# A change to a kernel

A Trainium2 kernel in raw Bass. Each change is traced through the code before it is run; then its result is given, and at the end why.

## The inputs

From the reference program:

~~~python
D_MODEL = 1024
BATCH = 1
SEQ = 256
DEPTH = 2
DEC_BATCH = 8
DEC_SEQ = 4
PAST_LEN = 256
PAGE_SIZE = 128
N_HEADS = 8
HEAD_DIM = D_MODEL // N_HEADS
IDX_HEADS = 8
IDX_DIM = 64
IDX_TOPK = 256
IDX_QBLOCK = 64
ATTN_SCALE = HEAD_DIM ** -0.5
ATTN_SPLITS = (N_HEADS * HEAD_DIM,
               2 * N_HEADS * HEAD_DIM,
               3 * N_HEADS * HEAD_DIM,
               3 * N_HEADS * HEAD_DIM + IDX_HEADS * IDX_DIM,
               3 * N_HEADS * HEAD_DIM + IDX_HEADS * IDX_DIM + IDX_DIM)
ATTN_IN = 3 * N_HEADS * HEAD_DIM + IDX_HEADS * IDX_DIM + IDX_DIM + IDX_HEADS
GM_CHUNK = 128
GM_WIDTH = D_MODEL
GM_GROUPS = 8
GM_GROUP_DIM = GM_WIDTH // GM_GROUPS
D_FF = 2816
N_EXPERTS = 8
TOP_K_EXPERTS = 2
D_FF_EXPERT = 3584
N_ATTN_LAYERS = (DEPTH + 1) // 2
N_GMLP_LAYERS = DEPTH // 2
EPS = 1e-6
NEG = -1e30
kernel_name = 'dsa_gmlp_hybrid_step'
~~~

The reference program's inputs, by name, type and shape:

~~~text
x_prompt: float32 [1, 256, 1024]
x_sample: float32 [8, 4, 1024]
cache_k: float32 [1, 20, 128, 8, 128]
cache_v: float32 [1, 20, 128, 8, 128]
cache_kidx: float32 [1, 20, 128, 64]
page_table: int32 [8, 2]
norm_mix: float32 [2, 1024]
norm_ffn: float32 [2, 1024]
attn_w_in: float32 [1, 1024, 3656]
attn_g_q: float32 [1, 128]
attn_g_k: float32 [1, 128]
attn_g_kidx: float32 [1, 64]
attn_w_out: float32 [1, 1024, 1024]
gm_w_in: float32 [1, 1024, 2048]
gm_ln_g: float32 [1, 1024]
gm_ln_b: float32 [1, 1024]
gm_w_s: float32 [1, 8, 128, 128]
gm_b_s: float32 [1, 8, 128]
gm_w_out: float32 [1, 1024, 1024]
ffn_w_gate: float32 [1, 1024, 2816]
ffn_w_up: float32 [1, 1024, 2816]
ffn_w_down: float32 [1, 2816, 1024]
moe_w_router: float32 [1, 1024, 8]
moe_w_gate: float32 [1, 8, 1024, 3584]
moe_w_up: float32 [1, 8, 1024, 3584]
moe_w_down: float32 [1, 8, 3584, 1024]
~~~

## The kernel

This version passes the check below. Parts that the changes do not touch are left out, as marked.

~~~python
import itertools
from contextlib import ExitStack
import concourse.bass as bass
from concourse import mybir
from concourse.alu_op_type import AluOpType as ALU
F32 = mybir.dt.float32
F32R = mybir.dt.float32r
I32 = mybir.dt.int32
ACT = mybir.ActivationFunctionType
AX = mybir.AxisListType
P = 128
D = 1024
KD = D // P
NP = 256
NSEQ, TS = 8, 4
NS = NSEQ * TS
T = NP + NS
ROWS = [P, P, NS]
H, HD = 8, 128
# ... lines 20 to 26 left out
E = 8
CH = 512
NCH = DFE // CH
SLOT = KD * CH
RING = 7
EPS = 1e-6
NEG = -1e30
MARK = -3e38
MARKED = -2e38
SCALE = HD ** -0.5
MAXBLK = (T + P - 1) // P
ITEMS = E * MAXBLK
FAR = 1000.0
V_AT = 11
QU = 4
WRING = 4
NV = 5
WD = 3
GATE, UP, DOWN = range(3)
HALF = SLOT // 2
# ... lines 47 to 50 left out
PRO = [(GATE, 0), (UP, 0)]
PER_ITEM = len(BODY)
HI = 2 * PER_ITEM
HPRO = 2 * len(PRO)
NH = 3
U0 = 2 * RING
class Bank:
    def __init__(self, banks, full, freed):
        self.banks, self.full_sem, self.freed_sem = banks, full, freed
        self.order, self.index = [], {}
    def add(self, name, consumer):
        self.index[name] = len(self.order)
        self.order.append(consumer)
    def ap(self, name):
        return self.banks[self.index[name] % len(self.banks)]
    def full(self, name):
        return self.full_sem, self.index[name] + 1
    def freed(self, name):
        n = self.index[name]
        who = self.order[n]
        return self.freed_sem[who], self.order[:n + 1].count(who)
    def free_sem(self, name):
        return self.freed_sem[self.order[self.index[name]]]
    def room(self, engine, name):
        n = self.index[name] - len(self.banks)
        if n >= 0:
            who = self.order[n]
            engine.wait_ge(self.freed_sem[who], self.order[:n + 1].count(who))
def build(nc, a, out):
    ctx = ExitStack()
    def sem(name):
        return ctx.enter_context(nc.semaphore(name))
    def sb(name, shape, dt=F32, stack=None):
        return (stack or ctx).enter_context(nc.sbuf_tensor(name, shape, dt))
    def both(name, shape, stack=None):
        with ExitStack() as under:
            bits12 = sb(name + "_r", shape, F32R, stack=under)
        return sb(name, shape, stack=stack), bits12
# ... lines 89 to 101 left out
    under = ExitStack()
# ... lines 103 to 105 left out
    iota = sb("iota", [P, P])
# ... lines 107 to 114 left out
    rt = sb("rt", [P, T], stack=trunk)
# ... lines 116 to 119 left out
    under = ExitStack()
# ... lines 121 to 125 left out
    small = sb("small", [35, P], stack=early)
# ... lines 127 to 150 left out
    under = ExitStack()
# ... lines 152 to 154 left out
    under = ExitStack()
# ... lines 156 to 169 left out
    under = ExitStack()
# ... lines 171 to 198 left out
    gm.close()
    dense.close()
    trunk.close()
    moe = ExitStack()
    wqh = sb("wqh", [P, NH, HALF], F32R, stack=moe)
    assert NH * HALF >= 2 * KD * T + 1024
    htok = sb("htok", [P, 5, D], F32R, stack=moe)
    sel = sb("sel", [P, 3, E], stack=moe)
    slot_of = sb("slot_of", [P, 3, ITEMS + 1], stack=moe)
    comb = sb("comb", [P, 3, ITEMS + 1], stack=moe)
# ... lines 209 to 216 stand in the diff
    route = ExitStack()
    lg = sb("lg", [P, 3, 2 * E], stack=route)
    wk = sb("wk", [P, 3, 2 * E], stack=route)
    r8 = sb("r8", [P, 3, 8], stack=route)
    l8 = sb("l8", [P, 3, 8], stack=route)
    ex = sb("ex", [P, 3, E], stack=route)
# ... lines 223 to 235 stand in the diff
    router_only.close()
    wql = sb("wql", [P, NH, HALF], F32R, stack=moe)
    empty = sb("empty", [P, ITEMS, 2], I32, stack=moe)
    entry = sb("entry", [P, 3, 2, 2], I32, stack=moe)
# ... lines 240 to 242 left out
    first = sb("first", [P, 3, E], stack=moe)
# ... lines 244 to 246 left out
    ss = sb("ss", [P, 2, 4], stack=moe)
    rtok = sb("rtok", [P, 4], stack=moe)
# ... lines 249 to 252 left out
    banks = [ctx.enter_context(nc.psum_tensor(f"bank{i}", [P, 512], F32)) for i in range(8)]
    a_full, a_act, a_dve = sem("a_full"), sem("a_act"), sem("a_dve")
    b_full, b_act, b_dve = sem("b_full"), sem("b_act"), sem("b_dve")
    A = Bank(banks[0:6], a_full, {"act": a_act, "dve": a_dve})
    B = Bank(banks[6:8], b_full, {"act": b_act, "dve": b_dve})
    w_in = [sem(f"w_in{i}") for i in range(RING)]
    x_in = [sem(f"x_in{i}") for i in range(3)]
    par_in, pt_in, kip_in, gm_in, wr_in, ws_in = (sem(n) for n in
        ("par_in", "pt_in", "kip_in", "gm_in", "wr_in", "ws_in"))
    const, zeros, chain, achain, pchain = (sem(n) for n in ("const", "zeros", "chain", "achain", "pchain"))
    sq_act, sq_dve, root, h_ready = (sem(n) for n in ("sq_act", "sq_dve", "root", "h_ready"))
    par_ok, kisq_ok, kiroot, kiT_ok, kip2_ok, kieps_ok = (sem(n) for n in ("par_ok", "kisq_ok", "kiroot", "kiT_ok", "kip2_ok", "kieps_ok"))
    hg_ready = sem("hg_ready")
    score_ok, masked, smask_ok, selw_ok = (sem(n) for n in ("score_ok", "masked", "smask_ok", "selw_ok"))
    qsq, qroot, qk_ok = (sem(n) for n in ("qsq", "qroot", "qk_ok"))
    neg_ok, exp_ok, p_ok = (sem(n) for n in ("neg_ok", "exp_ok", "p_ok"))
    kt_free, part_used = sem("kt_free"), sem("part_used")
    v_head, v_tail, v_used, o_used = (sem(n) for n in ("v_head", "v_tail", "v_used", "o_used"))
    pair_ok, stat_zero, stat_head = (sem(n) for n in ("pair_ok", "stat_zero", "stat_head"))
    qz_ok = sem("qz_ok")
    stored, kv_stored = sem("stored"), sem("kv_stored")
    ln_ok, lnroot, ws_ok, wsS_ok = (sem(n) for n in ("ln_ok", "lnroot", "ws_ok", "wsS_ok"))
    mk_ok, mix_ok, ln_bad = (sem(n) for n in ("mk_ok", "mix_ok", "ln_bad"))
    moe_zero, neg_m1, ex_ok, sel_ok, items_ok = (sem(n) for n in ("moe_zero", "neg_m1", "ex_ok", "sel_ok", "items_ok"))
    d_head, d_tail, p_tail, d_used = (sem(n) for n in ("d_head", "d_tail", "p_tail", "d_used"))
    h_head, h_tail, hh_head, hh_tail = (sem(n) for n in ("h_head", "h_tail", "hh_head", "hh_tail"))
# ... lines 279 to 291 stand in the diff
    gathers, scatters, looks = sem("gathers"), sem("scatters"), sem("looks")
    heTh_ok, xgh_ok, hoh_ok, yh_ok = (sem(n) for n in ("heTh_ok", "xgh_ok", "hoh_ok", "yh_ok"))
    sg_ok, he_ok, heT_ok, xg_ok, pickT_ok, y_ok, pick_ok, sc_ok = (sem(n) for n in
        ("sg_ok", "he_ok", "heT_ok", "xg_ok", "pickT_ok", "y_ok", "pick_ok", "sc_ok"))
# ... lines 296 to 327 left out
    for half in range(2):
# ... lines 329 to 331 left out
        for half in range(2):
# ... lines 333 to 368 left out
    for half in range(2):
# ... lines 370 to 381 left out
        if m == 5:
            for t in range(3):
                A.add(("xo", t, 0), "act")
    B.add("rtT", "dve")
# ... lines 386 to 396 stand in the diff
        return ring[slot][:, 0:KD * n].rearrange("p (k f) -> p k f", k=KD)
    w_att, w_o = a["attn_w_in"][0], a["attn_w_out"][0]
    w_fg, w_fu, w_fd = a["ffn_w_gate"][0], a["ffn_w_up"][0], a["ffn_w_down"][0]
    w_gi, w_go = a["gm_w_in"][0], a["gm_w_out"][0]
# ... lines 401 to 412 left out
        last = min(4 * i + 3, NFB - 1)
        stream += [(("fg", i), A.full(("fg", last))), (("fu", i), A.full(("fu", last)))]
    for half in range(2):
        for part in range(3):
# ... lines 417 to 431 left out
    for half in range(2):
# ... lines 433 to 436 left out
    for half in range(2):
        for part in range(3):
            quarters += [(("fd", half, part), "rows", q) for q in range(min(8, NFB - 8 * part) // 2)]
    for half in range(2):
# ... lines 441 to 459 left out
    def value_page(n, ring=ring):
        return ring[slot["vp", n // 4]][:, D * (n % 4):D * (n % 4) + D]
    def value_heads(n):
        return vh[:, (2, 0, 1, 3, 4)[n % NV], :]
    def of_pair(g, pg, e, part, bank=None):
# ... lines 465 to 469 left out
    def expert_slot(g):
        return (N0 + g) % RING
    def arrival(i, g):
# ... lines 473 to 479 stand in the diff
        if m < 2:
            return htok[:, 2 * low + m, :]
        return htok[NS * low:NS * low + NS, 4, :]
    def half_of(g, h, ring=ring):
        return ring[expert_slot(g)][:, HALF * h:HALF * h + HALF]
    def place(kind, c, h=1):
        return 2 * BODY.index((kind, c)) + h
    def after_half(i, p):
        return q_used, i * HI + (U0 + HPRO + p + 1)
# ... lines 489 to 509 left out
    N_STORED = 0
# ... lines 511 to 515 left out
    def _(sp):
        sp.dma_start(pt_i[0:1, :], a["page_table"].rearrange("(o b) n -> o (b n)", o=1)).then_inc(pt_in, 16)
        for m in range(1, 3):
            src = x_prompt[P * m:P * m + P, :] if m < 2 else x_sample
            sp.dma_start(xin[0:ROWS[m], m, :], src).then_inc(x_in[m], 16)
        for n, (name, _) in enumerate(stream):
# ... lines 522 to 552 left out
            elif name[0] in ("kp", "vp"):
                for j in range(2 * PAGES):
                    pg = sp.value_load(pt_i[0:1, 4 * name[1] + j:4 * name[1] + j + 1], min_val=0, max_val=n_pool - 1)
                    src = cache[name[0]][bass.ds(pg, 1), :, :].rearrange("o s c -> (o s) c")
# ... lines 557 to 563 left out
            elif name[0] == "fd":
                _, half, part = name
                k = min(8, NFB - 8 * part)
                src = w_fd[1024 * part:1024 * part + P * k, CH * half:CH * half + CH]
# ... lines 568 to 574 left out
        def expert_tile(e, g, kind, c):
            s, got = expert_slot(g), w_in[expert_slot(g)]
            if kind != DOWN:
                w = a["moe_w_gate" if kind == GATE else "moe_w_up"][0]
                src = w[bass.ds(e, 1), :, CH * c:CH * c + CH].rearrange("o (k p) f -> p (o k) f", p=P)
# ... lines 580 to 592 left out
        last_item = sp.value_load(cnt_i[0:1, 0:1], min_val=E - 1, max_val=ITEMS - 1)
# ... lines 594 to 602 left out
    def _(pool):
        done = [0]
        def link(ins):
            done[0] += 1
            ins.then_inc(pchain, 1)
            pool.wait_ge(pchain, done[0])
# ... lines 609 to 612 left out
        def select(t, op, fill, base, pattern, cm):
            return nc.gpsimd.affine_select(out=t, in_=t, compare_op=op, fill=fill, base=base, pattern=pattern,
                                           channel_multiplier=cm)
# ... lines 616 to 654 left out
        select(sc1[:], ALU.is_ge, NEG, P, [[-1, NP]], 1).then_inc(masked, 1)
# ... lines 656 to 658 left out
        for part in range(2):
# ... lines 660 to 663 left out
        pool.wait_ge(stored, 16 * 3)
# ... lines 665 to 667 left out
        select(wsT[:], ALU.is_ge, 0.0, 0, [[0, 8], [1, P]], -1).then_inc(ws_ok, 1)
        memsets((upper[:], 1.0))
        select(upper[:], ALU.is_ge, 0.0, -1, [[1, P]], -1)
        nc.gpsimd.iota(iota[:], [[1, P]], base=0, channel_multiplier=0, allow_small_or_imprecise_dtypes=True)
# ... lines 672 to 685 stand in the diff
        link(last)
        for q in range(4):
# ... lines 688 to 694 stand in the diff
                last = nc.gpsimd.tensor_scalar(slot_of[0:r, m, E * blk:E * blk + E], pos[0:r, m, :], -FAR - P * blk, None, ALU.add)
        link(last)
        nc.gpsimd.tensor_copy(slot_of[NS:2 * NS, 2, E:ITEMS], slot_of[0:NS, 2, E:ITEMS]).then_inc(late_ok, 1)
        pool.wait_ge(hoh_ok, 6)
        for m in range(3):
            pool.dma_start(x_rows[P * m + P:P * m + P + ROWS[m], :], token_rows(m, 0).bitcast(F32)).then_inc(x_set, 16)
        pool.dma_start(x_rows[0:P, :], token_rows(0, 0).bitcast(F32)).then_inc(xg_in, 16)
        pool.wait_ge(*A.freed(("ho", 2, 1)))
        pool.wait_ge(x_set, 16 * 3)
        for m in range(3):
            pool.dma_start(x_rows[P * m + P:P * m + P + ROWS[m], :], token_rows(m, 1).bitcast(F32), accum_op=ALU.add)\
# ... lines 706 to 710 left out
        pool.wait_ge(late_ok, 1)
# ... lines 712 to 732 left out
        parts = mine[:].rearrange("p m c k e -> p (m c k) e")
# ... lines 734 to 738 left out
        for m in range(3):
            for choice in range(2):
                pool.sem_inc(looks, 1)
                pool.indirect_dma_start(
                    out=slot_rows, in_=entry[0:ROWS[m], m, choice, :], in_offset=None,
                    out_offset=bass.IndirectOffsetOnAxis(ap=row_at[0:ROWS[m], m, choice:choice + 1], axis=0))\
                    .then_inc(table_in, 16)
        pool.wait_ge(x_set, 16 * 6)
        pool.wait_ge(xg_in, 16)
        pool.wait_ge(z_set, 16 * 3)
        pool.wait_ge(z_in, 16)
# ... lines 750 to 755 stand in the diff
            pool.dma_start(dst[:], slots_of_item[bass.ds(item, 1), :, :].rearrange("o p c -> (o p) c"))\
                .then_inc(landed, 16)
        with pool.Fori(0, last_item) as i:
# ... lines 759 to 761 left out
            pool.wait_ge(ga_full, i * 2 + 2)
            pool.sem_inc(gathers, 1)
            pool.indirect_dma_start(out=xgr[:], out_offset=None, in_=x_rows,
                                    in_offset=bass.IndirectOffsetOnAxis(ap=slots_from[:, 0:1], axis=0)).then_inc(xg_in, 16)
# ... lines 766 to 773 left out
        pool.wait_ge(z_in, last_item * 16 + 16)
# ... lines 775 to 778 left out
    def _(act):
        nonlocal N_STORED
        done = [0]
        def link(ins):
            done[0] += 1
            ins.then_inc(achain, 1)
            act.wait_ge(achain, done[0])
        def copy(dst, src):
            return nc.scalar.activation(dst, src, ACT.Copy)
# ... lines 788 to 792 left out
        def heads_before(stop):
            while split[0] < stop:
                n = split[0]
                act.wait_ge(*arrived_at[quarters[n][0]])
                ahead, first = (WRING, 0) if n < F0 else (WD, F0)
# ... lines 798 to 801 left out
        def h_heads(ready, seen, src=hL):
# ... lines 803 to 999 left out
        nc.scalar.activation(rk[0:NS, 2:3], sums[0:NS, T + 2 * E:T + 2 * E + 1], ACT.Sqrt, bias=epst[0:NS, 0:1],
                             scale=1.0 / D)
        nc.scalar.activation(rt[:], sums[:, 0:T], ACT.Sqrt, bias=epst[:, 0:1], scale=1.0 / D).then_inc(b_act, 1)
        for half in range(2):
            heads_before(GV0 + QU * half + QU + WD)
            for m in range(3):
# ... lines 1006 to 1008 left out
                nc.scalar.activation(gv[0:r, m, CH * half:CH * half + CH], A.ap(("gv", m, half))[0:r, :], ACT.Gelu,
                                     scale=rk[0:r, m:m + 1]).then_inc(a_act, 1)
        for q in range(2):
            act.wait_ge(*A.full(("wst", q)))
            copy(wsT[:, 4 * q:4 * q + 4, :], A.ap(("wst", q))[:].rearrange("p (g i) -> p g i", g=4)).then_inc(a_act, 1)
        act.wait_ge(ln_ok, 1)
        nc.scalar.activation(mv[:, 0:2, 2:3], mv[:, 0:2, 1:2], ACT.Sqrt, bias=epst[:, 0:1])
        nc.scalar.activation(mv[0:NS, 2, 2:3], mv[0:NS, 2, 1:2], ACT.Sqrt, bias=epst[0:NS, 0:1]).then_inc(lnroot, 1)
        for c in range(KD):
            heads_before(GU0 + c + 1 + WD)
            act.wait_ge(*A.freed(("gu", c)))
            nc.scalar.activation(gu[:, c, :], gu[:, c, :], ACT.Gelu).then_inc(gelu_ok, 1)
# ... lines 1021 to 1026 stand in the diff
            nc.scalar.activation(out, A.ap(("xo", m, half))[0:r, :], ACT.Square,
                                 accum_out=ss[0:r, half, m:m + 1]).then_inc(ss_ok, 1)
        def take_xtok(m, half):
            r = ROWS[m]
            copy(xtok[0:r, m, CH * half:CH * half + CH], A.ap(("xo", m, half))[0:r, :]).then_inc(a_act, 1)
        nc.scalar.activation(rtok[0:1, 3:4], epst[0:1, 0:1], ACT.Sqrt)
# ... lines 1033 to 1038 stand in the diff
                for t in range(3):
# ... lines 1040 to 1092 stand in the diff
        act.wait_ge(items_ok, 1)
        last_item = act.value_load(cnt_i[0:1, 0:1], min_val=E - 1, max_val=ITEMS - 1)
        def act_body(i, tiles):
            halves = 2 * len(tiles)
            last = tiles is LAST
            for p in range(3, halves if last else halves + 3):
                head(i, HPRO + p)
# ... lines 1100 to 1107 left out
                if p == TURN_PICK + 2 and last:
                    act.wait_ge(pg_full, 1)
                    copy(pickT[:, 0:T], banks[7][:, 0:T]).then_inc(pickT_ok, 1)
                if p in TAKE and not last:
                    half = TAKE[p]
                    act.wait_ge(*after_half(i, place(UP, NCH - 1, half)))
                    act.wait_ge(ga_full, i * 2 + (half + 3))
# ... lines 1115 to 1119 left out
            for half in range(2):
# ... lines 1121 to 1127 left out
                else:
                    nc.scalar.activation(ysb[:, part], banks[4 + half][:], ACT.Copy,
                                         scale=slots_to[:, 1:2].bitcast(F32))\
# ... lines 1131 to 1140 left out
    def _(dve):
        v = nc.vector
        done = [0]
        def link(ins):
            done[0] += 1
            ins.then_inc(chain, 1)
            dve.wait_ge(chain, done[0])
# ... lines 1148 to 1292 left out
        for name, dst in (("v", tok), ("kt", ktok)):
# ... lines 1294 to 1297 left out
        def softmax_in(u, rows, nh, w, bank, mask, freed=a_dve):
# ... lines 1299 to 1402 left out
        for half in range(2):
# ... lines 1404 to 1420 left out
        for m in range(3):
# ... lines 1422 to 1426 left out
            ins = v.bn_aggr(mv[0:r, m, 0:2], bn[0:r, m, :])
# ... lines 1428 to 1443 left out
        for c in range(KD):
# ... lines 1445 to 1447 left out
            if c == 1:
                dve.wait_ge(*A.full("wsr"))
                v.tensor_copy(wst4[:], A.ap("wsr")[0:NS, 0:8 * TS].rearrange("p (g i) -> p g i", g=8)).then_inc(a_dve, 1)
# ... lines 1451 to 1461 left out
        for g in range(8):
# ... lines 1463 to 1467 left out
            v.tensor_tensor(hL[:, g, NP:T].rearrange("p (b i) -> p b i", i=TS),
                            bank[:, NP:T].rearrange("p (b i) -> p b i", i=TS),
                            bsb[:, g, 0:TS].unsqueeze(1).broadcast_to([P, NSEQ, TS]), ALU.add).then_inc(a_dve, 1)
            dve.wait_ge(*A.freed(("mix", g)))
            dve.wait_ge(gelu_ok, g + 1)
            v.tensor_tensor(hL[:, g, :], hL[:, g, :], gu[:, g, :], ALU.mult).then_inc(mix_ok, 1)
# ... lines 1474 to 1519 stand in the diff
            link(v.reciprocal(cden[0:NS, 2, 2:3], cden[0:NS, 2, 1:2]))
            for m in range(3):
                r = ROWS[m]
                last = v.tensor_scalar(comb[0:r, m, 1:1 + ITEMS].rearrange("p (b e) -> p b e", e=E),
# ... lines 1524 to 1574 stand in the diff
            minus(xgl[:, part, :], bank[:].rearrange("p (k s) -> p k s", k=4), xgh[:, part, :]).then_inc(xg_ok, 1)
        def hidden(i, c):
            dve.wait_ge(sg_ok, i * NCH + (c + 1))
            v.tensor_tensor(he[:], he[:], banks[2 + c % NCH % 2][:], ALU.mult).then_inc(he_ok, 1)
# ... lines 1579 to 1594 stand in the diff
            for p in range(3, halves if last else halves + 3):
                ends = last and p == halves - 2
                if ends:
                    dve.wait_ge(*after_half(i, place(UP, NCH - 1)))
                    hidden(i, NCH - 1)
                tail(i, HPRO + p)
                if p < halves and tiles[p // 2][0] == DOWN:
                    c = tiles[p // 2][1]
                    if p % 2 == (1 if last and c == NCH - 1 else 0):
                        heT_tails(i, c, *((heTl2, heTh2) if last and c == NCH - 1 else (heTl[:], heTh[:])))
                if p % 6 == 0 and p >= 6 and not ends:
# ... lines 1606 to 1612 stand in the diff
            for half in range(2 if last else 0):
                part = slice(CH * half, CH * half + CH)
                dve.wait_ge(yh_ok, half + 1)
                minus(ysbl[:, part], banks[4 + half][:], ysbh[:, part]).then_inc(y_ok, 1)
        GA_BANK = [banks[7], banks[1]]
        dve.wait_ge(late_ok, 1)
        dve.wait_ge(comb_ok, 1)
        with dve.Fori(0, last_item) as i:
            dve_body(i, BODY)
        dve_body(last_item, LAST)
# ... lines 1623 to 1626 left out
    def _(pe):
        mm = nc.tensor.matmul
# ... lines 1629 to 1650 left out
        def spare(bank, left, right, times):
            for _ in range(times):
                mm(bank[:], left, right, start=True, stop=True)
# ... lines 1654 to 1670 left out
        def to_tokens(group, src, m, half, ready):
            A.room(pe, group)
            pe.wait_ge(*ready)
            r = ROWS[m]
            for j in range(4):
                last = tr(A.ap(group)[0:r, P * j:P * j + P], src[:, 4 * half + j, P * m:P * m + r], ident[:])
            last.then_inc(a_full, 1)
        def project_tokens_split(name, half, n0, tails, seen=None):
# ... lines 1679 to 1805 left out
        for half in range(2):
# ... lines 1807 to 1944 left out
        for half in range(2):
# ... lines 1946 to 1965 left out
        for half in range(2):
# ... lines 1967 to 1990 left out
        def router(chunks):
            for c in chunks:
                pe.wait_ge(*A.freed(("go", c)))
            for c in chunks:
                rows = slice(NS * (c % 4), NS * (c % 4) + NS)
                last = mm(B.ap("rtT")[rows, 0:T], wrg[:, c, :], xT[:, c, :], start=(c < 4), stop=(c >= 4),
                          skip_group_check=True)
# ... lines 1998 to 2001 left out
        for c in range(KD):
            pe.wait_ge(h_tail, 3 * KD + 1 + c)
            for m in range(2):
# ... lines 2005 to 2007 left out
                if c == KD - 1:
                    read.then_inc(d_used, 1)
                    last.then_inc(a_full, 1)
# ... lines 2011 to 2018 left out
        for t in range(3):
            A.room(pe, ("xo", t, 1))
# ... lines 2021 to 2023 left out
        router(range(4, KD)).then_inc(b_full, 1)
        for t in range(3):
            tr(A.ap(("xo", t, 1))[0:ROWS[t], 3 * P:4 * P], xT[:, KD - 1, P * t:P * t + ROWS[t]], ident[:]).then_inc(a_full, 1)
        B.room(pe, "rt")
        pe.wait_ge(*B.freed("rtT"))
        for m in range(3):
            r = ROWS[m]
# ... lines 2031 to 2039 stand in the diff
            parts = list(range(min(m, 2) + 1)) if m < 3 else [0, 1, 2]
# ... lines 2041 to 2055 stand in the diff
                last = tr(bank[:, P * j:P * j + P], xgr[:, P * c:P * c + P], ident[:])
            last.then_inc(ga_full, 1)
        def scatter(k, bank):
            m, half = k % 3, k // 3
            part, left = slice(CH * half, CH * half + CH), pickT[:, P * m:P * m + P]
            mm(bank[:], left, ysbh[:, part], start=True, stop=False)
            mm(bank[:], left, ysbl[:, part], start=False, stop=True).then_inc(sc_full, 1)
        def half_tile(i, n, kind, c, last_item=False):
            h = n % 2
            pe.wait_ge(q_tail, i * HI + (U0 + n + 1))
            w_h, w_l = hi_buf(n), lo_buf(n)
# ... lines 2067 to 2073 left out
            else:
# ... lines 2075 to 2078 left out
                for j, k in steps:
                    left = slice(P * (2 * h + j), P * (2 * h + j) + P)
                    first, final = c == 0 and h == 0 and j == 0, c == NCH - 1 and h == 1 and j == 1
                    part = slice(1024 * j + CH * k, 1024 * j + CH * k + CH)
                    bank = banks[4 + k][:]
                    mm(bank, x_h[:, left], w_h[:, part], start=first, stop=False)
                    mm(bank, x_h[:, left], w_l[:, part], start=False, stop=False)
                    last = mm(bank, x_l[:, left], w_h[:, part], start=False, stop=final)
                    if ends and final and k == 0:
                        last.then_inc(y_half, 1)
            last.then_inc(q_used, 1)
        def turn(i, c):
            pe.wait_ge(he_ok, i * NCH + (c + 1))
# ... lines 2092 to 2112 stand in the diff
        def pe_body(i, tiles):
            last = tiles is LAST
            for p in range(2 * len(tiles)):
                kind, c = tiles[p // 2]
                if p % 2 and kind == DOWN and c == NCH - 2 and last:
                    turn(i, NCH - 1)
                if p % 2 == 0:
                    if kind == GATE:
                        if c == NCH:
                            pe.wait_ge(xg_ok, i * 2 + 3)
# ... lines 2123 to 2131 left out
                elif kind == GATE and c == NCH:
                    pe.wait_ge(xg_ok, i * 2 + 4)
# ... lines 2134 to 2166 left out
def kernel(**inputs):
# ... lines 2168 to 2172 left out
    arrays, ins, outs = {}, {}, {}
    for name in INS:
        x = np.ascontiguousarray(inputs[name])
        arrays[f"in_{name}"] = x
        ins[name] = nc.dram_tensor(f"in_{name}", x.shape, mybir.dt.from_np(x.dtype), kind="ExternalInput").ap()
    for name, shape in OUTS.items():
        outs[name] = nc.dram_tensor(f"out_{name}", shape, F32, kind="ExternalOutput").ap()
# ... lines 2180 to 2183 left out
~~~

## The check

Each version is built for the chip and then run in the instruction-level simulator with its race detector on. The run must end, and the outputs must be finite and agree with the reference within bounds. A version can fail by a data race, a semaphore race, a deadlock, NaN or inf, wrong values, a read of memory that it has not written, or a refusal by the build. The simulator fills memory that was never written with NaN and refuses most reads of bytes that still belong to an earlier tile.

## Change 1, to the kernel above

~~~diff
--- before.py
+++ after.py
@@ -209,8 +209,15 @@
     cnt_i = sb("cnt_i", [1, 1], I32, stack=moe)
     pick = sb("pick", [P, 3, P], F32R, stack=moe)
     pickT = sb("pickT", [P, 3 * P], F32R, stack=moe)
+    under = ExitStack()
+    squares = sb("squares", [P, 3, CH], stack=under)
+    under.close()
     xgh = sb("xgh", [P, KD, P], F32R, stack=moe)
     xgl = sb("xgl", [P, KD, P], F32R, stack=moe)
+    under = ExitStack()
+    first_hi = sb("first_hi", [P, HALF], F32R, stack=under)
+    under.close()
+    assert HALF == 2 * D
     ysb, ysbh = both("ysbh", [P, D], moe)
     xgr, ysbl = both("ysbl", [P, D], moe)
     heTh = sb("heTh", [P, CH], F32R, stack=moe)
@@ -223,13 +230,14 @@
     cden = sb("cden", [P, 3, 4], stack=route)
     pos = sb("pos", [P, 3, E], stack=route)
     cnt = sb("cnt", [P, 8], stack=route)
+    beyond = sb("beyond", [1, 2, E], stack=route)
     route.close()
     heTl = sb("heTl", [P, CH], F32R, stack=moe)
     he = sb("he", [P, CH], stack=moe)
     xtok = sb("xtok", [P, 3, D], stack=moe)
     router_only = ExitStack()
+    sb("first_lo", [P, HALF], F32R, stack=router_only)
     uT = sb("uT", [P, KD, T], stack=router_only)
-    squares = sb("squares", [P, 3, CH], stack=router_only)
     wr = sb("wr", [P, KD, E], stack=router_only)
     wrg = sb("wrg", [P, KD, NS], stack=router_only)
     lgT = sb("lgT", [P, T], stack=router_only)
@@ -279,13 +287,12 @@
     q_head, q_tail, q_used = sem("q_head"), sem("q_tail"), sem("q_used")
     usq_ok, usum_ok, r_ok, rk_ok, silu_ok, prod_ok, gelu_ok = (sem(n) for n in
         ("usq_ok", "usum_ok", "r_ok", "rk_ok", "silu_ok", "prod_ok", "gelu_ok"))
-    late_ok = sem("late_ok")
+    late_ok, cnt_ok, dup_ok = sem("late_ok"), sem("cnt_ok"), sem("dup_ok")
     y_half = sem("y_half")
     hs_ok = sem("hs_ok")
     ss_zero, ss_ok, ssum_ok, rroot, uT_ok, wrg_ok = (sem(n) for n in
         ("ss_zero", "ss_ok", "ssum_ok", "rroot", "uT_ok", "wrg_ok"))
     t_full, pg_full, ga_full, sc_full = (sem(n) for n in ("t_full", "pg_full", "ga_full", "sc_full"))
-    ro_full, xgr_ok = sem("ro_full"), sem("xgr_ok")
     comb_ok, table_set, table_in, from_in, to_in, y_out = (sem(n) for n in
         ("comb_ok", "table_set", "table_in", "from_in", "to_in", "y_out"))
     x_set, z_set, xg_in, z_in, xtok_in = (sem(n) for n in ("x_set", "z_set", "xg_in", "z_in", "xtok_in"))
@@ -386,11 +393,10 @@
     B.add("rt", "dve")
     for t in range(3):
         A.add(("xo", t, 1), "act")
-    for m in range(3):
-        for half in range(2):
+    for half in range(2):
+        for m in range(3):
             A.add(("ho", m, half), "dve")
-    A.add("pos", "dve")
-    A.add("spare", "dve")
+    B.add("pos", "dve")
     def cols(w, c0, n):
         return w[:, c0:c0 + n].rearrange("(k p) f -> p k f", p=P)
     def tile_cols(slot, n):
@@ -473,7 +479,7 @@
         s = expert_slot(g)
         return w_in[s], i * (16 * PER_ITEM // RING) + 16 * (base_count[s] + g // RING + 1)
     def hi_buf(n):
-        return wqh[:, n % NH, :]
+        return wqh[:, n % NH, :] if n else first_hi[:]
     def lo_buf(n):
         return wql[:, n % NH, :]
     def token_rows(m, low):
@@ -672,14 +678,17 @@
         nc.gpsimd.memset(ss[:], 0.0).then_inc(ss_zero, 1)
         pool.wait_ge(stored, 16 * 4)
         pool.wait_ge(*A.freed(("go", KD - 1)))
-        nc.gpsimd.memset(empty[:].bitcast(F32), 0.0)
-        nc.gpsimd.iota(first[:], [[0, 3], [P, E]], base=0, channel_multiplier=0, allow_small_or_imprecise_dtypes=True)
-        for t, v in ((slot_of, -FAR), (comb, 0.0), (sel, 0.0), (lg, MARK), (l8, MARK), (pickT, 0.0), (ysbh, 0.0)):
-            last = nc.gpsimd.memset(t[:] if t.dtype == F32 else t[:].bitcast(F32), v)
-        link(last)
+        for t, v in ((lg, MARK), (l8, MARK), (sel, 0.0), (slot_of, -FAR)):
+            last = nc.gpsimd.memset(t[:], v)
+        last.then_inc(moe_zero, 1)
+        pool.wait_ge(moe_zero, 1)
         last = nc.gpsimd.memset(htok[2 * NS:P, 4, :].bitcast(F32), 0.0)
         last.then_inc(moe_zero, 1)
-        pool.wait_ge(moe_zero, 1)
+        pool.wait_ge(moe_zero, 2)
+        nc.gpsimd.memset(comb[:], 0.0)
+        nc.gpsimd.memset(empty[:].bitcast(F32), 0.0)
+        link(nc.gpsimd.memset(pickT[:].bitcast(F32), 0.0))
+        nc.gpsimd.iota(first[:], [[0, 3], [P, E]], base=0, channel_multiplier=0, allow_small_or_imprecise_dtypes=True)
         nc.gpsimd.iota(empty[:, :, 0], [[0, ITEMS]], base=0, channel_multiplier=1)
         for choice in range(2):
             last = nc.gpsimd.iota(entry[:, :, choice, 0], [[P, 3]], base=P, channel_multiplier=1)
@@ -688,7 +697,26 @@
             part = slice(q * ITEMS // 4, (q + 1) * ITEMS // 4)
             pool.dma_start(slot_rows.rearrange("(i p) c -> p i c", p=P)[:, part, :], empty[:, part, :])\
                 .then_inc(table_set, 16)
+        def small(ins):
+            link(ins)
+        pool.wait_ge(cnt_ok, 1)
+        for blk in range(1, MAXBLK):
+            last = nc.gpsimd.tensor_scalar(beyond[:, blk - 1, :], cnt[0:1, 0:E], P * blk + 0.5, float(E), ALU.is_ge, ALU.mult)
+        small(last)
+        for n in (4, 2, 1):
+            small(nc.gpsimd.tensor_tensor(beyond[:, :, 0:n], beyond[:, :, 0:n], beyond[:, :, n:2 * n], ALU.add))
+        small(nc.gpsimd.tensor_scalar(beyond[:, :, 1:2], beyond[:, :, 0:1], 0.5, float(E), ALU.is_ge, ALU.mult))
+        small(nc.gpsimd.tensor_tensor(beyond[:, 0, 2:3], beyond[:, 0, 1:2], beyond[:, 1, 1:2], ALU.add))
+        nc.gpsimd.tensor_scalar(cnt_i[0:1, 0:1], beyond[:, 0, 2:3], float(E - 1), None, ALU.add).then_inc(items_ok, 1)
         pool.wait_ge(items_ok, 1)
+        pool.wait_ge(rroot, 2)
+        nc.gpsimd.tensor_tensor(cden[:, 0:2, 0], r8[:, 0:2, 0], rtok[:, 0:2], ALU.mult)
+        small(nc.gpsimd.tensor_scalar(ex[:], sel[:], 1.0, -NEG, ALU.subtract, ALU.mult))
+        small(nc.gpsimd.tensor_tensor(cden[0:NS, 2, 0:1], r8[0:NS, 2, 0:1], rtok[0:NS, 2:3], ALU.mult))
+        small(nc.gpsimd.tensor_tensor(ex[:], ex[:], lg[:, :, 0:E], ALU.add))
+        small(nc.gpsimd.tensor_scalar(cden[0:NS, 2, 0:1], cden[0:NS, 2, 0:1], -1.0, None, ALU.mult))
+        nc.gpsimd.tensor_scalar(cden[:, 0:2, 0], cden[:, 0:2, 0], -1.0, None, ALU.mult).then_inc(neg_m1, 1)
+        pool.wait_ge(neg_m1, 1)
         for m in range(3):
             r = ROWS[m]
             for blk in range(1, MAXBLK):
@@ -750,6 +778,7 @@
         pool.wait_ge(table_in, 16 * 6)
         pool.wait_ge(items_ok, 1)
         last_item = pool.value_load(cnt_i[0:1, 0:1], min_val=E - 1, max_val=ITEMS - 1)
+        pool.wait_ge(q_used, U0 + 1)
         slots_of_item = slot_rows.rearrange("(i p) c -> i p c", p=P)
         def look_up(dst, item, landed):
             pool.sem_inc(looks, 1)
@@ -1021,6 +1050,12 @@
         act.wait_ge(ln_ok, 4)
         store(o_gv, gv[0:NS, 2, :])
         h_heads(mix_ok, 0)
+        def head(i, n):
+            if n % 2 == 0:
+                act.wait_ge(*arrival(i, n // 2))
+            if n >= NH:
+                act.wait_ge(q_used, i * HI + (U0 + n - NH + 1))
+            copy(hi_buf(n), half_of(n // 2, n % 2)).then_inc(q_head, 1)
         def half_squares(m, half):
             r = ROWS[m]
             out = xtok[0:r, m, CH:D] if half == 0 else squares[0:r, m, :]
@@ -1033,6 +1068,8 @@
         act.wait_ge(ss_zero, 1)
         for m in range(KD):
             heads_before(min(GO0 + m + 1 + WD, GO0 + KD))
+            if m == 2:
+                head(0, 0)
             act.wait_ge(*A.freed(("go", m)))
             nc.scalar.activation(uT[:, m, :], xT[:, m, :], ACT.Copy, scale=gT[:, 24 + m:25 + m]).then_inc(uT_ok, 1)
             if m == 6:
@@ -1040,53 +1077,43 @@
                     act.wait_ge(*A.full(("xo", t, 0)))
                     half_squares(t, 0)
                     take_xtok(t, 0)
+        act.wait_ge(stored, 16 * N_STORED)
         for t in range(3):
             act.wait_ge(*A.full(("xo", t, 1)))
             half_squares(t, 1)
+        take_xtok(0, 1)
         act.wait_ge(ssum_ok, 1)
         nc.scalar.activation(rtok[:, 0:3], ss[:, 0, 0:3], ACT.Sqrt, bias=epst[:, 0:1], scale=1.0 / D).then_inc(rroot, 1)
-        for t in range(3):
-            take_xtok(t, 1)
+        take_xtok(1, 1)
         act.wait_ge(rroot, 2)
-        act.wait_ge(stored, 16 * N_STORED)
-        for m in range(3):
-            for half in range(2):
+        for half in range(2):
+            if half:
+                take_xtok(2, 1)
+            for m in range(3):
                 act.wait_ge(*A.full(("ho", m, half)))
                 r = ROWS[m]
                 nc.scalar.activation(token_rows(m, 0)[:, CH * half:CH * half + CH], A.ap(("ho", m, half))[0:r, :], ACT.Copy,
                                      scale=rtok[0:r, m:m + 1]).then_inc(hoh_ok, 1)
         GA_BANK = [banks[7], banks[1]]
-        def take_rows(n, bank, half):
-            act.wait_ge(ro_full, n)
-            copy(xgr[:, CH * half:CH * half + CH], bank[:]).then_inc(xgr_ok, 1)
         def take_gathered(bank, half):
             return copy(xgh[:, 4 * half:4 * half + 4, :], bank[:].rearrange("p (k s) -> p k s", k=4)).then_inc(xgh_ok, 1)
-        def head(i, n):
-            if n % 2 == 0:
-                act.wait_ge(*arrival(i, n // 2))
-            if n >= NH:
-                act.wait_ge(q_used, i * HI + (U0 + n - NH + 1))
-            copy(hi_buf(n), half_of(n // 2, n % 2)).then_inc(q_head, 1)
         def silu(i, c):
             nc.scalar.activation(he[:], banks[c % NCH % 2][:], ACT.Silu).then_inc(sg_ok, 1)
         def take_heT(i, c, dst):
             act.wait_ge(t_full, i * NCH + (c + 1))
             copy(dst, banks[6][:]).then_inc(heTh_ok, 1)
         act.wait_ge(*B.full("rt"))
-        for n in range(NH):
-            head(0, n)
-        act.wait_ge(moe_zero, 1)
-        for half in range(2):
-            take_rows(half + 1, banks[6 + half], half)
+        head(0, 1)
         for half in range(2):
             act.wait_ge(ga_full, half + 1)
             take_gathered(banks[6 + half], half)
-        for m in range(3):
-            act.wait_ge(neg_m1, m + 1)
-            nc.scalar.activation(ex[0:ROWS[m], m, :], ex[0:ROWS[m], m, :], ACT.Exp, bias=cden[0:ROWS[m], m, 0:1],
-                                 accum_out=cden[0:ROWS[m], m, 1:2]).then_inc(ex_ok, 1)
-        for n in range(NH, HPRO + 3):
+        for n in range(2, HPRO + 3):
             head(0, n)
+            if n == HPRO - 1:
+                act.wait_ge(neg_m1, 1)
+                for m in range(3):
+                    nc.scalar.activation(ex[0:ROWS[m], m, :], ex[0:ROWS[m], m, :], ACT.Exp, bias=cden[0:ROWS[m], m, 0:1],
+                                         scale=rtok[0:ROWS[m], m:m + 1], accum_out=cden[0:ROWS[m], m, 1:2]).then_inc(ex_ok, 1)
             if n == HPRO:
                 act.wait_ge(q_used, U0 + 2)
                 silu(0, 0)
@@ -1474,46 +1501,48 @@
             if g:
                 h_tail_of(g - 1)
         h_tail_of(KD - 1)
+        def minus(dst, src, head):
+            return v.tensor_tensor(dst, src, head.bitcast(F32), ALU.subtract)
+        def tail(i, n):
+            dve.wait_ge(q_head, i * HI + (n + 1))
+            minus(lo_buf(n), half_of(n // 2, n % 2), hi_buf(n)).then_inc(q_tail, 1)
         for m in range(KD):
             residual("go", m)
             tails_before(GO0 + min(m + 1 + WD, KD))
+            if m == 3:
+                tail(0, 0)
         dve.wait_ge(*B.full("rtT"))
         v.tensor_copy(lgT[:], B.ap("rtT")[:, 0:T]).then_inc(b_dve, 1)
-        dve.wait_ge(ss_ok, 6)
-        v.tensor_tensor(ss[:, 0, :], ss[:, 0, :], ss[:, 1, :], ALU.add).then_inc(ssum_ok, 1)
-        dve.wait_ge(rroot, 1)
-        v.reciprocal(rtok[:, 0:3], rtok[:, 0:3]).then_inc(rroot, 1)
-        dve.wait_ge(rroot, 2)
         dve.wait_ge(moe_zero, 1)
         dve.wait_ge(*B.full("rt"))
-        for m in range(3):
-            r = ROWS[m]
-            last = v.tensor_scalar(lg[0:r, m, 0:E], B.ap("rt")[0:r, E * m:E * m + E], rtok[0:r, m:m + 1], None, ALU.mult)
-        last.then_inc(b_dve, 1)
+        v.tensor_copy(lg[:, 0:2, 0:E], B.ap("rt")[:, 0:2 * E].rearrange("p (m e) -> p m e", m=2))
+        v.tensor_copy(lg[0:NS, 2, 0:E], B.ap("rt")[0:NS, 2 * E:3 * E]).then_inc(b_dve, 1)
         dve.wait_ge(*B.freed("rt"))
         for m in range(3):
             last = v.max(r8[0:ROWS[m], m, :], lg[0:ROWS[m], m, 0:E])
         link(last)
-        for m in range(3):
-            last = v.tensor_copy(l8[0:ROWS[m], m, 0:2], r8[0:ROWS[m], m, 0:2])
-        link(last)
+        v.tensor_copy(l8[:, 0:2, 0:2], r8[:, 0:2, 0:2])
+        link(v.tensor_copy(l8[0:NS, 2, 0:2], r8[0:NS, 2, 0:2]))
         for m in range(3):
             r = ROWS[m]
             last = v.match_replace(wk[0:r, m, :], l8[0:r, m, :], lg[0:r, m, :], MARK)
-        link(last)
-        for m in range(3):
-            last = v.tensor_scalar(sel[0:ROWS[m], m, :], wk[0:ROWS[m], m, 0:E], MARKED, None, ALU.is_lt)
-        last.then_inc(sel_ok, 1)
+        dve.wait_ge(ss_ok, 6)
+        v.tensor_tensor(ss[:, 0, :], ss[:, 0, :], ss[:, 1, :], ALU.add).then_inc(ssum_ok, 1)
+        dve.wait_ge(ssum_ok, 1)
+        v.tensor_scalar(sel[:, 0:2, :], wk[:, 0:2, 0:E], MARKED, None, ALU.is_lt)
+        v.tensor_scalar(sel[0:NS, 2, :], wk[0:NS, 2, 0:E], MARKED, None, ALU.is_lt).then_inc(sel_ok, 1)
+        dve.wait_ge(rroot, 1)
+        v.reciprocal(rtok[:, 0:3], rtok[:, 0:3]).then_inc(rroot, 1)
+        dve.wait_ge(rroot, 2)
         dve.wait_ge(sel_ok, 1)
-        def minus(dst, src, head):
-            return v.tensor_tensor(dst, src, head.bitcast(F32), ALU.subtract)
-        for m in range(3):
-            for half in range(2):
-                r, part = ROWS[m], slice(CH * half, CH * half + CH)
-                dve.wait_ge(hoh_ok, 2 * m + half + 1)
-                v.scalar_tensor_tensor(out=token_rows(m, 1)[:, part], in0=A.ap(("ho", m, half))[0:r, :],
-                                       scalar=rtok[0:r, m:m + 1], in1=token_rows(m, 0)[:, part].bitcast(F32),
-                                       op0=ALU.mult, op1=ALU.subtract).then_inc(a_dve, 1)
+        def rows_tail(m, half):
+            r, part = ROWS[m], slice(CH * half, CH * half + CH)
+            dve.wait_ge(hoh_ok, 3 * half + m + 1)
+            v.scalar_tensor_tensor(out=token_rows(m, 1)[:, part], in0=A.ap(("ho", m, half))[0:r, :],
+                                   scalar=rtok[0:r, m:m + 1], in1=token_rows(m, 0)[:, part].bitcast(F32),
+                                   op0=ALU.mult, op1=ALU.subtract).then_inc(a_dve, 1)
+        rows_tail(0, 0)
+        rows_tail(1, 0)
         def combine():
             dve.wait_ge(ex_ok, 3)
             v.reciprocal(cden[:, 0:2, 2:3], cden[:, 0:2, 1:2])
@@ -1524,51 +1553,31 @@
                                        ex[0:r, m, :].unsqueeze(1).broadcast_to([r, MAXBLK, E]),
                                        cden[0:r, m, 2:3], None, ALU.mult)
             last.then_inc(comb_ok, 1)
-        dve.wait_ge(*A.full("pos"))
-        v.tensor_copy(cnt[:, 0:E], A.ap("pos")[:, 3 * E:4 * E])
-        v.tensor_copy(pos[:, 0:2, :], A.ap("pos")[:, 0:2 * E].rearrange("p (m e) -> p m e", m=2))
-        v.tensor_copy(pos[0:NS, 2, :], A.ap("pos")[0:NS, 2 * E:3 * E]).then_inc(a_dve, 1)
-        dve.wait_ge(*A.freed("pos"))
-        for m in range(3):
-            r = ROWS[m]
-            last = v.scalar_tensor_tensor(out=pos[0:r, m, :], in0=pos[0:r, m, :], scalar=FAR, in1=sel[0:r, m, :],
-                                          op0=ALU.add, op1=ALU.mult)
-        link(last)
-        for m in range(3):
-            last = v.tensor_scalar(slot_of[0:ROWS[m], m, 0:E], pos[0:ROWS[m], m, :], -FAR, None, ALU.add)
-        link(last)
-        link(v.tensor_copy(slot_of[NS:2 * NS, 2, 0:E], slot_of[0:NS, 2, 0:E]))
+        dve.wait_ge(*B.full("pos"))
+        v.scalar_tensor_tensor(out=pos[:, 0:2, :], in0=B.ap("pos")[:, 0:2 * E].rearrange("p (m e) -> p m e", m=2),
+                               scalar=FAR, in1=sel[:, 0:2, :], op0=ALU.add, op1=ALU.mult)
+        v.scalar_tensor_tensor(out=pos[0:NS, 2, :], in0=B.ap("pos")[0:NS, 2 * E:3 * E], scalar=FAR, in1=sel[0:NS, 2, :],
+                               op0=ALU.add, op1=ALU.mult).then_inc(b_dve, 1)
+        v.tensor_copy(cnt[:, 0:E], B.ap("pos")[:, 3 * E:4 * E]).then_inc(cnt_ok, 1)
+        dve.wait_ge(*B.freed("pos"))
+        v.tensor_scalar(slot_of[:, 0:2, 0:E], pos[:, 0:2, :], -FAR, None, ALU.add)
+        link(v.tensor_scalar(slot_of[0:NS, 2, 0:E], pos[0:NS, 2, :], -FAR, None, ALU.add))
+        v.tensor_copy(slot_of[NS:2 * NS, 2, 0:E], slot_of[0:NS, 2, 0:E]).then_inc(dup_ok, 1)
         def picks(item):
             for m in range(3):
-                r = P
-                last = v.tensor_scalar(pick[0:r, m, :], iota[0:r, :], slot_of[0:r, m, bass.ds(item, 1)], None,
-                                       ALU.is_equal)
+                if m == 2:
+                    dve.wait_ge(dup_ok, 1)
+                last = v.tensor_scalar(pick[:, m, :], iota[:], slot_of[:, m, bass.ds(item, 1)], None, ALU.is_equal)
             return last
         picks(0).then_inc(pick_ok, 1)
-        for m in range(3):
-            r = ROWS[m]
-            v.tensor_scalar(cden[0:r, m, 0:1], r8[0:r, m, 0:1], -1.0, None, ALU.mult)
-            last = v.tensor_scalar(ex[0:r, m, :], sel[0:r, m, :], 1.0, -NEG, ALU.subtract, ALU.mult)
-        link(last)
-        for m in range(3):
-            r = ROWS[m]
-            v.tensor_tensor(ex[0:r, m, :], ex[0:r, m, :], lg[0:r, m, 0:E], ALU.add).then_inc(neg_m1, 1)
-        link(v.tensor_reduce(r8[0:1, 0, 0:1], cnt[0:1, 0:E], AX.X, ALU.max))
-        link(v.tensor_scalar(r8[0:1, 0, 1:2], r8[0:1, 0, 0:1], float(P), float(E), ALU.is_gt, ALU.mult))
-        link(v.tensor_scalar(r8[0:1, 0, 2:3], r8[0:1, 0, 0:1], float(2 * P), float(E), ALU.is_gt, ALU.mult))
-        link(v.tensor_tensor(r8[0:1, 0, 3:4], r8[0:1, 0, 1:2], r8[0:1, 0, 2:3], ALU.add))
-        v.tensor_scalar(cnt_i[0:1, 0:1], r8[0:1, 0, 3:4], float(E - 1), None, ALU.add).then_inc(items_ok, 1)
-        dve.wait_ge(items_ok, 1)
-        last_item = dve.value_load(cnt_i[0:1, 0:1], min_val=E - 1, max_val=ITEMS - 1)
+        for m, half in ((2, 0), (0, 1), (1, 1), (2, 1)):
+            rows_tail(m, half)
         def add_back(i, k, bank):
             m, half = k % 3, k // 3
             dve.wait_ge(sc_full, k + 1)
             x = xtok[0:ROWS[m], m, CH * half:CH * half + CH]
             v.scalar_tensor_tensor(out=x, in0=bank[0:ROWS[m], :], scalar=comb[0:ROWS[m], m, bass.ds(i, 1)],
                                    in1=x, op0=ALU.mult, op1=ALU.add).then_inc(sc_ok, 1)
-        def tail(i, n):
-            dve.wait_ge(q_head, i * HI + (n + 1))
-            minus(lo_buf(n), half_of(n // 2, n % 2), hi_buf(n)).then_inc(q_tail, 1)
         def gathered_tails(bank, half, n):
             dve.wait_ge(xgh_ok, n)
             part = slice(4 * half, 4 * half + 4)
@@ -1579,16 +1588,17 @@
         def heT_tails(i, c, low, high):
             dve.wait_ge(heTh_ok, i * NCH + (c + 1))
             minus(low, banks[6][:], high).then_inc(heT_ok, 1)
-        tail(0, 0)
-        for half in range(2):
-            gathered_tails(banks[6 + half], half, half + 1)
-        for n in range(1, NH + 1):
-            tail(0, n)
-        for n in range(NH + 1, HPRO + 3):
+        gathered_tails(banks[6], 0, 1)
+        tail(0, 1)
+        gathered_tails(banks[7], 1, 2)
+        for n in range(2, HPRO + 3):
             tail(0, n)
         dve.wait_ge(q_used, U0 + HPRO)
         hidden(0, 0)
+        dve.wait_ge(moe_zero, 2)
         combine()
+        dve.wait_ge(items_ok, 1)
+        last_item = dve.value_load(cnt_i[0:1, 0:1], min_val=E - 1, max_val=ITEMS - 1)
         def dve_body(i, tiles):
             halves = 2 * len(tiles)
             last = tiles is LAST
@@ -1606,7 +1616,7 @@
                     dve.wait_ge(*after_half(i, place(UP, p // 6)))
                     hidden(i, p // 6)
                 if p == LAST_PICK and last:
-                    dve.wait_ge(ro_full, 2)
+                    dve.wait_ge(ga_full, 2)
                     picks(i).then_inc(pick_ok, 1)
                 if p in TAKE and not last:
                     gathered_tails(GA_BANK[TAKE[p]], TAKE[p], i * 2 + (TAKE[p] + 3))
@@ -2031,9 +2041,8 @@
             last = mm(B.ap("rt")[0:r, E * m:E * m + E], lgT[:, P * m:P * m + r], sum4[:, 0:E], start=True, stop=True)
         last.then_inc(b_full, 1)
         for m in range(3):
-            for half in range(2):
-                to_tokens(("ho", m, half), uT, m, half, (uT_ok, KD))
-        A.room(pe, "pos")
+            to_tokens(("ho", m, 0), uT, m, 0, (uT_ok, KD))
+        B.room(pe, "pos")
         pe.wait_ge(sel_ok, 1)
         for m in range(4):
             r = ROWS[m] if m < 3 else P
@@ -2041,15 +2050,20 @@
             for k in parts:
                 kr = ROWS[k]
                 left = upper[0:kr, 0:r] if k == m else ones[0:kr, 0:r]
-                last = mm(A.ap("pos")[0:r, E * m:E * m + E], left, sel[0:kr, k, :], start=(k == 0), stop=(k == parts[-1]))
-        last.then_inc(a_full, 1)
-        def gather_rows(half, bank):
-            part = slice(CH * half, CH * half + CH)
-            for m in range(2):
-                for low in range(2):
-                    mm(bank[:], pick[:, m, :], token_rows(m, low)[:, part], start=(m == 0 and low == 0), stop=False)
-            last = mm(bank[:], pick[:, 2, :], htok[:, 4, part], start=False, stop=True)
-            last.then_inc(ro_full, 1)
+                last = mm(B.ap("pos")[0:r, E * m:E * m + E], left, sel[0:kr, k, :], start=(k == 0), stop=(k == parts[-1]))
+        last.then_inc(b_full, 1)
+        for m in range(3):
+            to_tokens(("ho", m, 1), uT, m, 1, (uT_ok, KD))
+        def gather_columns(half, bank):
+            for m, low in ((0, 0), (0, 1), (1, 0), (1, 1), (2, 0)):
+                if m == 2 or low:
+                    pe.wait_ge(*A.freed(("ho", m, half)))
+                rows = token_rows(m, low) if m < 2 else htok[:, 4, :]
+                for j in range(4):
+                    c = 4 * half + j
+                    last = mm(bank[:, P * j:P * j + P], rows[:, P * c:P * c + P], pick[:, m, :],
+                              start=(m == 0 and low == 0 and j == 0), stop=(m == 2), skip_group_check=True)
+            last.then_inc(ga_full, 1)
         def turn_rows(half, bank):
             for j in range(4):
                 c = 4 * half + j
@@ -2092,21 +2106,16 @@
             for j in range(4):
                 last = tr(banks[6][:, P * j:P * j + P], he[:, P * j:P * j + P], ident[:])
             last.then_inc(t_full, 1)
-        A.room(pe, "spare")
-        pe.wait_ge(moe_zero, 1)
-        spare(A.ap("spare"), pickT[:, 0:P], ysbh[:, 0:CH], 10)
-        pe.wait_ge(*A.freed(("ho", 2, 1)))
+        pe.wait_ge(moe_zero, 2)
+        pe.wait_ge(*B.freed("rt"))
+        pe.wait_ge(*B.freed("pos"))
+        pe.wait_ge(cnt_ok, 1)
         pe.wait_ge(pick_ok, 1)
-        pe.wait_ge(*B.freed("rt"))
         for half in range(2):
-            gather_rows(half, banks[6 + half])
-        for half in range(2):
-            pe.wait_ge(xgr_ok, half + 1)
-            turn_rows(half, banks[6 + half])
-        spare(A.ap("spare"), pickT[:, 0:P], ysbh[:, 0:CH], 5)
-        pe.wait_ge(*A.freed("pos"))
-        pe.wait_ge(xg_ok, 2)
+            gather_columns(half, banks[6 + half])
         for n in range(HPRO):
+            if n < 2:
+                pe.wait_ge(xg_ok, n + 1)
             half_tile(0, n, *PRO[n // 2])
         pe.wait_ge(items_ok, 1)
         last_item = pe.value_load(cnt_i[0:1, 0:1], min_val=E - 1, max_val=ITEMS - 1)
~~~

### Trace

1. Hunks in order:
   - SBUF: `squares` is placed over `xgh`/`xgl`, and `first_hi` over `ysbh`/`ysbl`. `beyond` joins `route`. An unnamed `first_lo` heads `router_only`.
   - Semaphores: `cnt_ok` and `dup_ok` are new; `ro_full` and `xgr_ok` go.
   - Banks: `ho` is ordered half-major, `pos` moves to B, and `spare` is dropped.
   - `hi_buf(0)` becomes `first_hi`.
   - Pool: the memsets are reordered with `moe_zero` at 1 and 2, and item count, `cden[..0]` and `ex` move here. A `q_used` wait precedes the lookups.
   - ACT: `head(0, 0)` comes early, the stored wait moves up, the `ho` copies are half-major, and Exp gets `scale=rtok`.
   - DVE: early `tail(0, 0)`, unscaled `lg`, `rows_tail`, `pos` and picks changed.
   - PE: `gather_columns` replaces row gather plus transposes, and the spare matmuls go.

2. SBUF overlays. `xgh` and `xgl` take 4096 B each, 8192 B together; `squares` takes 3*512*4 = 6144 B of that. `first_hi` takes 2048*4 = 8192 B, which is exactly `ysbh` plus `ysbl`, so `squares` and `first_hi` are disjoint. Could the first indirect gather into `xgr` overwrite `first_hi` early? Pool waits `q_used, U0 + 1`, the first half tile's release, before its lookups. That closes it. Which gm or dense tensors lie beneath these offsets is in lines left out.

3. `first_lo` covers bytes 0 to 8191 of the area that becomes `wql[:, 0, :]`. `uT` (8*288*4 = 9216 B) now runs from 8192 to 17407, under `wql[1]` and `wql[2]`. Does `tail(0, 1)` destroy `uT` while PE transposes from it? DVE has passed `rows_tail(2, 1)`, hence `hoh_ok` 6, hence the last `ho` full. Closed.

4. `route` sums to 192+192+96+96+96+48+96+32+64 = 912 B, inside the 2048 B of `heTl`. DVE writes `heTl` only after `combine()` (`ex_ok` 3), `late_ok` and `comb_ok`. Pool's reads of `cnt`, `beyond` and `pos` precede `late_ok`. Closed.

5. Pool arithmetic. MAXBLK is 3, so `beyond` holds rows for 128.5 and 256.5. Folding over n = 4, 2, 1 is linked each time, then 0.5 thresholds give 0 or 8 each, summed plus 7. That equals the old count. `ex` becomes (sel-1)*1e30 + lg, and Exp applies `rtok` with bias -max*rtok, which matches the scaled softmax. Rows not covered by data hold MARK, and -3e38 - 1e30 stays finite. `r8` and `sel` were waited on by DVE before `cnt_ok`, and Pool holds `cnt_ok`. These Pool operations touch only SBUF. Closed.

6. `comb` memset now follows `moe_zero` 2. Can it race with `combine()`? The memset of `pickT` behind it is linked, and Pool then reaches `neg_m1`. ACT waits for that before `ex_ok`, and DVE waits `ex_ok` 3. Closed.

7. PSUM. `pos` in B takes the bank of `rtT`, freed by DVE. PE waits `B.freed("rt")`, `B.freed("pos")` and `cnt_ok` before writing banks 6 and 7, so the late `cnt` copy is covered too. In `gather_columns` only m=0, low=0, j=0 has `start`. It writes all 128 partitions and so clears the bits of the whole bank, and the Trainium skill's PSUM page says a later matmul on clear bits overwrites. The four column blocks therefore accumulate correctly, and the product rows.T @ pick is already the transposed gather.

8. Who wrote `htok` before PE reads it? Token rows are written by ACT (hi, `hoh_ok`) and DVE (lo, `a_dve`). `hoh_ok` runs half-major: half 0 gives 1, 2, 3; half 1 gives 4, 5, 6. PE waits inside the gather only under `if m == 2 or low:`. Half 0, (0, 0): no wait here, but `pick_ok` 1 was waited, and DVE reached `picks(0)` after `rows_tail(0, 0)` and `rows_tail(1, 0)`, so `hoh_ok` was at least 2. (0, 1) waits `A.freed(("ho", 0, 0))`. (1, 0) is covered by `hoh_ok` 2. (2, 0) waits `A.freed(("ho", 2, 0))`, so `hoh_ok` 3. Half 0 is ordered.

9. Half 1, (0, 0): `rows = token_rows(0, 0)`, columns 512 to 1023, written by ACT in `act.wait_ge(*A.full(("ho", 0, 1)))` and the activation that makes `hoh_ok` 4. PE takes no wait at this matmul. Does an earlier one imply value 4? The strongest is `A.freed(("ho", 2, 0))`, from DVE's third `rows_tail`, which waited only `hoh_ok` 3. `cnt_ok` and `pick_ok` precede it on DVE. `moe_zero` 2 comes from Pool before any `hoh_ok` wait.

10. Could bank reuse supply the edge? A has six banks. `ho` (0, 1), (1, 1) and (2, 1) sit six places after `xo` (0, 1), (1, 1) and (2, 1), so `A.room` waits on ACT's `take_xtok` copies. The last, `take_xtok(2, 1)`, stands before ACT's half 1 `ho` loop. It gives nothing about value 4. PE filling the `ho` bank orders ACT after PE's transpose, not the matmul after ACT's write.

11. The following wait, at (0, 1), is `A.freed(("ho", 0, 1))`. It would imply `hoh_ok` 4, but it comes after the four matmuls at (0, 0). DVE issues `rows_tail(2, 0)` before `(0, 1)`, and half 1's first matmuls go to bank 7 right behind half 0. The (1, 0) reads in half 1 likewise lack `hoh_ok` 5, since the wait before them implies only 4.

12. The old code waited `A.freed(("ho", 2, 1))` before `gather_rows`, which covered all six writes; that wait went with the removed block. No printed instruction orders ACT's second-half hi rows before PE's reads.

13. Remaining places. `head(0, 0)` waits for its tile's arrival and `tail(0, 0)` for `q_head` 1; neither needs a later PE step that is printed. Half tile n = 0 waits `xg_ok` 1 and n = 1 waits 2, in DVE's order. `pick` for m = 2 waits `dup_ok`. No cycle appears.

14. The forecast is an unordered SBUF access: the half 1 matmul on `htok[:, 0, 512:1024]` against ACT's copy behind `hoh_ok` 4, with a second pair at `hoh_ok` 5. The missing edge holds on every schedule, so the race detector should report it before any value comparison. The unseen memory beneath the early `first_hi` write is only a lesser possibility.

Verdict before the run: it fails with a data race (chance of passing: 14 in 100).

### Result

The version failed with a data race.

~~~text
RaceCondition: Single-core race (core 0)
READ(htok) without proper synchronization with prior op WRITE(htok) which is Activation instruction #420, but this READ is only synchronized with Activation instructions through #419.
Prior Instruction I-2506 : ACT Activation wait:S[a_full]>=224 out=[dt.float32r@htok_set+512:[[5120, 128], [1, 512]]] in=[dt.float32@bank1_set:[[512, 128], [1, 512]], 0, dt.float32@rtok_set:[[4, 128], [1, 1]], 0] func=ActivationFunctionType.Copy  update:S[hoh_ok]++1
Current Instruction I-8896 :  PE Matmult out=[dt.float32@bank7_set:[[512, 128], [1, 128]]] in=[dt.float32r@pick_set:[[384, 128], [1, 128]], dt.float32r@htok_set+512:[[5120, 128], [1, 128]]] start_tensor_calc=True stop_tensor_calc=False tile_size=(128, 128) tile_position=(0, 0) 
~~~

## Trying a fix

Steps 9 and 11 found it: Activation #420 is the write behind `hoh_ok` 4, into `htok` from column 512 through `bank1`; the PE matmul into `bank7` is ordered only through #419. The `hoh_ok` 5 pair is the same slip; both hi reads need that count.

~~~diff
--- before.py
+++ after.py
@@ -2059,4 +2059,6 @@
                 if m == 2 or low:
                     pe.wait_ge(*A.freed(("ho", m, half)))
+                else:
+                    pe.wait_ge(hoh_ok, 3 * half + m + 1)
                 rows = token_rows(m, low) if m < 2 else htok[:, 4, :]
                 for j in range(4):
~~~

Each hi read of m 0 and 1 now waits for its own half-major count: 1, 2, 4 and 5. Low rows and m = 2 keep their freed waits. ACT raises `hoh_ok` in order and needs nothing from this gather before value 6, so no cycle arises. The later counted increments follow the earlier ones on ACT. What remains is a fault hidden behind this early stop, likely in the overlays or half tiles; passing is favoured. Chance of passing: 80 in 100.

The patched version passed the check.

The run confirms a cure: the `else` wait supplies the missing order, and the patched version was not run on a chip. "both hi reads need that count" is wrong: (0, 0) needs 4 and (1, 0) needs 5, as the patch has it. In half 0 the added waits for 1 and 2 are already implied by `pick_ok`. No part of the change is given up, and the run showed no fault hidden behind the early stop, in the overlays, the half tiles or elsewhere.

## Why change 1 failed

The deciding rule is in the Trainium skill's architecture overview: engines run independently, and unsynchronised access to the same memory is a real hazard. A chip is therefore exposed too: PE may gather the bytes that lay in `htok` before ACT's copy. No run measured how often it would lose the race. Before the change, one wait for the last `ho` group to be freed stood ahead of the whole row gather and ordered every read of the token rows after its write.

The trace in hindsight. Steps 9 to 12 decided it; step 10 rightly excluded bank reuse, whose edge ends at `take_xtok(2, 1)`, the ACT instruction just before the racing write. The last sentence of step 12 is too broad: for m = 2, `A.freed(("ho", 2, 1))` at (2, 0) implies `hoh_ok` 6 before those rows are read, so of the second-half hi rows only the (0, 0) and (1, 0) reads lack an edge. The message does not show the second of these; the patched version waits there too. Step 2 left the memory beneath `first_hi` and `squares` to lines left out; the patched version keeps both overlays and passes, which settles that doubt for the simulator only.

To carry over. When one wait covering a whole producer loop is split into waits inside a consumer loop, list for each iteration, including those whose branch takes no wait, the producer count it needs and the highest count already implied. Do this for every outer trip, since an edge that suffices for half 0 need not reach half 1.
